# A change to a kernel

A Trainium2 kernel in Tile. Each change is traced through the code before it is run; then its result is given, and at the end why.

## The inputs

From the reference program:

~~~python
D_MODEL = 1024
BATCH = 1
SEQ = 256
DEPTH = 4
CHUNK = 64
N_MIXERS = 3
N_RET = (DEPTH + 2) // 3
N_CONV = (DEPTH + 1) // 3
N_SB = DEPTH // 3
RET_HEADS = 4
RET_DK = D_MODEL // RET_HEADS
RET_DV = 2 * D_MODEL // RET_HEADS
ROPE_BASE = 10000.0
CONV_WIDTH = 31
SB_HEADS = 16
SB_DH = D_MODEL // SB_HEADS
SB_BLOCK = 128
D_FF = 4 * D_MODEL
EPS = 1e-6
kernel_name = "hybrid_ret_conv_stickbreak_trunk"
_drawn_inputs = setup_inputs
def setup_inputs(seed: int = 0) -> dict:
    key = jax.random.key(seed)
    ks = iter(jax.random.split(key, 32))
    f32 = jnp.float32
    def nrm(shape, scale):
        return jax.random.normal(next(ks), shape, f32) * scale
    def gain(shape):
        return 1.0 + 0.02 * jax.random.normal(next(ks), shape, f32)
    D = D_MODEL
    return {
        "x": jax.random.normal(next(ks), (BATCH, SEQ, D), f32),
        "norm_mix": gain((DEPTH, D)),
        "norm_ffn": gain((DEPTH, D)),
        "ret_w_in": nrm((N_RET, D, 6 * D), D ** -0.5),
        "ret_q_norm": gain((N_RET, RET_DK)),
        "ret_k_norm": gain((N_RET, RET_DK)),
        "ret_gn_w": gain((N_RET, 2 * D)),
        "ret_gn_b": nrm((N_RET, 2 * D), 0.01),
        "ret_w_out": nrm((N_RET, 2 * D, D), (2 * D) ** -0.5),
        "conv_pw1_w": nrm((N_CONV, D, 2 * D), D ** -0.5),
        "conv_pw1_b": nrm((N_CONV, 2 * D), 0.01),
        "conv_dw_w": nrm((N_CONV, CONV_WIDTH, D), CONV_WIDTH ** -0.5),
        "conv_dw_b": nrm((N_CONV, D), 0.01),
        "conv_ln_w": gain((N_CONV, D)),
        "conv_ln_b": nrm((N_CONV, D), 0.01),
        "conv_pw2_w": nrm((N_CONV, D, D), D ** -0.5),
        "conv_pw2_b": nrm((N_CONV, D), 0.01),
        "sb_w_in": nrm((N_SB, D, 3 * D), D ** -0.5),
        "sb_q_norm": gain((N_SB, SB_DH)),
        "sb_k_norm": gain((N_SB, SB_DH)),
        "sb_w_out": nrm((N_SB, D, D), D ** -0.5),
        "ffn_w1": nrm((DEPTH, D, D_FF), D ** -0.5),
        "ffn_w2": nrm((DEPTH, D_FF, D), D_FF ** -0.5),
        "final_norm": gain((D,)),
    }
def setup_inputs(seed=0):
    import zlib
    import numpy as np
    out = dict(_drawn_inputs(seed))
    spreads = {}
    factors = {'ret_q_norm': 3.941,
     'ret_k_norm': 3.81,
     'ret_gn_w': 3.886,
     'ret_gn_b': 7.832,
     'conv_pw1_b': 8.0,
     'conv_dw_b': 5.859,
     'conv_ln_w': 5.426,
     'conv_ln_b': 8.0,
     'conv_pw2_b': 7.444,
     'sb_q_norm': 28.374,
     'sb_k_norm': 27.884,
     'final_norm': 8.431}
    for name, (base, spread) in spreads.items():
        noise = np.random.default_rng([zlib.crc32(name.encode()), seed]).standard_normal(out[name].shape)
        drawn = base * np.exp(spread * noise) if base else spread * noise
        out[name] = __import__('jax').numpy.asarray(drawn.astype(out[name].dtype))
    for name, factor in factors.items():
        out[name] = (out[name] * factor).astype(out[name].dtype)
    return out
~~~

## The kernel

This version passes the check below. Parts that the changes do not touch are left out, as marked.

~~~python
import numpy as np
from contextlib import ExitStack
import concourse.bass as bass
import concourse.tile as tile
from concourse import mybir
from concourse._compat import with_exitstack
F32 = mybir.dt.float32
F32R = mybir.dt.float32r
I32 = mybir.dt.int32
AF = mybir.ActivationFunctionType
ALU = mybir.AluOpType
AX = mybir.AxisListType
P = 128
D = 1024
S = 256
DFF = 4096
DEPTH = 4
NM = 3
RH = 4
DK = 256
DV = 512
CH = 64
CW = 31
CW0 = 25
SH = 16
DH = 64
EPS = 1e-6
DST = 6
SB_ORDER = (
    "p00 p01 r p02 p03 p10 n0 p11 p12 p13 u0 t0 p20 n1 l0 s0 p21 p22 w02 p23 n2 w00 u1 t1 p30 l1 p31 p32 s1"
    " w01 w12 p33 w10 u2 t2 w11 v00 n3 l2 s2 v01 v02 w22 v03 u3 t3 w20 v10 l3 v11 s3 w21 v12 w32 v13 w31 w30"
    " m0 m1",
    "m2 m3",
)
PET = (2, 3, 4, 5, 6, 7)
DVT = (0, 1)
NG = 8
HW = S + NG - 1
SW = P + NG // 2 - 1
HL = S + CW
RAWW = 8 * HW
MANUAL = {mybir.EngineType.DVE, mybir.EngineType.PE, mybir.EngineType.Pool, mybir.EngineType.Activation}
NEG = -1e30
OUT_ORDER = [(kb, p) for g in (0, 2) for kb in range(4) for p in (g, g + 1)]
def _b_pair(name, l, c0, nkb):
    return [(name, l, "b", kb, c0) for kb in range(nkb)]
def _plan():
    u = []
    for i in range(DEPTH):
        kind, j = i % NM, i // NM
        if kind == 0:
            for h in range(RH):
                if i == h == 0:
                    u += [("ret_w_in", j, "qk", kb, 0) for kb in range(4)]
                    continue
                u += _b_pair("ret_w_in", j, h * DK, 2)
                u += _b_pair("ret_w_in", j, D + h * DK, 2)
            for h in range(RH):
                u += [("ret_w_in", j, "a", kb, 2 * D + h * DV) for kb in range(4)]
            for h in range(RH):
                u += [("ret_w_in", j, "a", kb, 4 * D + h * DV) for kb in range(4)]
            u += [("ret_w_out", j, "b", kb, p * 256) for kb, p in OUT_ORDER]
        elif kind == 1:
            for p in range(4):
                u += _b_pair("conv_pw1_w", j, D + p * 256, 2)
                u += _b_pair("conv_pw1_w", j, p * 256, 2)
            for kb in range(2):
                for p in range(4):
                    u += [("conv_pw2_w", j, "b", kb, p * 256)]
        else:
            for b in range(4):
                u += [("sb_w_in", j, "qk", kb, b * 256) for kb in range(4)]
            for c in range(2):
                u += [("sb_w_in", j, "a", kb, 2 * D + c * 512) for kb in range(4)]
            for kb in range(2):
                for p in range(4):
                    u += [("sb_w_out", j, "b", kb, p * 256)]
        for p in range(16):
            u += _b_pair("ffn_w1", i, p * 256, 2)
        if i + 1 < DEPTH:
            for p in range(4):
                u += _b_pair("ffn_w2", i, p * 256, 8)
        else:
            for c in range(2):
                u += [("ffn_w2", i, "a", kb, c * 512) for kb in range(16)]
    return u
PLAN = _plan()
NUNIT = len(PLAN)
UPC = 2
NCHUNK = NUNIT // UPC
def _pack_weights(inp):
    out = np.empty((NCHUNK, P, UPC * 1024), np.float32)
    for n, (name, l, kind, kb, c0) in enumerate(PLAN):
        w = inp[name][l]
        nk, nc_ = (4, 256) if kind == "b" else (2, 512)
        blk = w[kb * nk * P : (kb + 1) * nk * P]
        if kind == "qk":
            blk = np.concatenate([blk[:, c0 : c0 + 256], blk[:, D + c0 : D + c0 + 256]], axis=1)
        else:
            blk = blk[:, c0 : c0 + nc_]
        o = out[n // UPC, :, (n % UPC) * 1024 : (n % UPC + 1) * 1024]
        o.reshape(P, nk, nc_)[...] = blk.reshape(nk, P, nc_).transpose(1, 0, 2)
    return out
def _param_cols():
    off, cols = 0, {}
    def add(key, n):
        nonlocal off
        cols[key] = off
        off += n
    add("norm_mix", DEPTH * 8)
    add("norm_ffn", DEPTH * 8)
    for j in range(2):
        add(("rq", j), 2)
        add(("rk", j), 2)
    add("pw1b", 16)
    add("dww", len(DVT) * CW)
    add("dwp", 3 * len(PET) * 16)
    add("dwb", 8)
    add("lnw", 8)
    add("lnb", 8)
    add("pw2b", 8)
    add("sq", 1)
    add("sk", 1)
    return cols, off
PCOL, NPCOL = _param_cols()
NP0 = 2 * DEPTH * 8
def _pack_params(inp):
    out = np.zeros((P, NPCOL), np.float32)
    def put(key, vec):
        v = vec.reshape(-1, P).T
        out[:, PCOL[key] : PCOL[key] + v.shape[1]] = v
    put("norm_mix", inp["norm_mix"])
    put("norm_ffn", inp["norm_ffn"])
    for j in range(2):
        put(("rq", j), inp["ret_q_norm"][j])
        put(("rk", j), inp["ret_k_norm"][j])
    put("pw1b", inp["conv_pw1_b"][0])
    dw = inp["conv_dw_w"][0]
    for i, t in enumerate(DVT):
        out[:, PCOL["dww"] + i * CW : PCOL["dww"] + (i + 1) * CW] = dw[:, t * P : (t + 1) * P].T
    for i, t in enumerate(PET):
        for f in range(3):
            for g in range(NG // 2):
                for s in range(4):
                    w = NG * s + 2 * g + f - 1
                    if 0 <= w < CW:
                        o = PCOL["dwp"] + (f * len(PET) + i) * 16 + g * 4
                        out[32 * s : 32 * s + 32, o : o + 4] = dw[w, t * P : (t + 1) * P].reshape(4, 32).T
    put("dwb", inp["conv_dw_b"][0])
    put("lnw", inp["conv_ln_w"][0])
    put("lnb", inp["conv_ln_b"][0])
    put("pw2b", inp["conv_pw2_b"][0])
    out[:DH, PCOL["sq"]] = inp["sb_q_norm"][0]
    out[DH:, PCOL["sq"]] = inp["sb_q_norm"][0]
    out[:DH, PCOL["sk"]] = inp["sb_k_norm"][0]
    out[DH:, PCOL["sk"]] = inp["sb_k_norm"][0]
    return out
def _const_cols():
    off, cols = 0, {}
    for key, n in [
        ("id", P), ("neg", P), ("U", P), ("m1", P), ("sc", 4), ("o32", 32), ("id32", 32), ("sel", 4),
        ("cos", S), ("sin", S), ("D", RH * 384),
    ]:
        cols[key] = off
        off += n
    return cols, off
CCOL, NCCOL = _const_cols()
def _consts():
    out = np.zeros((P, NCCOL), np.float32)
    def put(key, a):
        out[:, CCOL[key] : CCOL[key] + a.shape[1]] = a
    r = np.arange(P)
    put("id", np.eye(P))
    put("neg", np.where(r[:, None] >= r[None, :], NEG, 0.0))
    put("U", np.where(r[:, None] >= r[None, :], -1.0, 0.0))
    put("m1", np.full((P, P), -1.0))
    put("o32", np.full((P, 32), 1 / DK))
    put("id32", np.tile(np.eye(32), (4, 1)))
    put("sel", (r[:, None] // 32 == np.arange(4)[None, :]) / 32)
    put("sc", np.tile(np.array([[1 / 1024, 1 / 512, 1 / 256, 1 / 128]]), (P, 1)))
    half = DK // 2
    inv = np.float32(10000.0) ** (-np.arange(half, dtype=np.float32) / np.float32(half))
    ang = (np.arange(S, dtype=np.float32)[None, :] * inv[:, None].astype(np.float32)).astype(np.float32)
    put("cos", np.cos(ang.astype(np.float64)))
    put("sin", np.sin(ang.astype(np.float64)))
    t = np.arange(S)
    key, tok = t[:, None], t[None, :]
    same = key // CH == tok // CH
    for h in range(RH):
        lg = np.log(1.0 - 2.0 ** (-5.0 - h))
        m = np.where(same, np.exp(lg * np.abs(tok - key)), np.where(key < tok, np.exp(lg * (tok - key)), 0.0))
        out[:, CCOL["D"] + h * 384 : CCOL["D"] + h * 384 + 256] = m[:P]
        out[:, CCOL["D"] + h * 384 + 256 : CCOL["D"] + (h + 1) * 384] = m[P:, P:]
    return out
def v3(ap, a, b):
    return ap.rearrange("p (a b) -> p a b", a=a, b=b)
class Trunk:
    def __init__(self, ctx, tc, xT, w, prm, cst, fin, gn, out):
        self.tc, self.nc = tc, tc.nc
        self.w_d, self.out_d, self.x_d, self.fin_d, self.gn_d = w, out, xT, fin, gn
        pool = lambda name, bufs, **k: ctx.enter_context(tc.tile_pool(name=name, bufs=bufs, **k))
        self.cp = pool("cp", 1)
        self.raw = pool("raw", 3)
        self.wp = pool("wp", 5)
        self.zp = pool("zp", 1)
        self.big = pool("big", 36)
        self.t2 = pool("t2", 10)
        self.colp = pool("colp", 3)
        self.bc = pool("bc", 2)
        self.prp = pool("prp", 3)
        self.dram = pool("dram", 2, space=bass.MemoryType.DRAM)
        self.acc_p = pool("acc", 4, space=bass.MemoryType.PSUM)
        self.mis_p = pool("mis", 4, space=bass.MemoryType.PSUM)
        self.n = 0
        self.un = 0
        self.rawt = None
        nc = self.nc
        self.prm0 = self.cp.tile([P, NP0], F32, name="prm0", tag="prm0")
        self.prm = self.cp.tile([P, NPCOL - NP0], F32, name="prm", tag="prm")
        self.cst = self.cp.tile([P, NCCOL], F32, name="cst", tag="cst")
        self.rawt = self.raw.tile([P, RAWW], F32, name="raw0", tag="raw")
        self.raw1 = self.raw.tile([P, RAWW], F32, name="raw1", tag="raw")
        self.ones = self.tmp().bitcast(mybir.dt.bfloat16)[:, :512]
        nc.gpsimd.memset(self.ones, 1.0)
        self.warm(11)
        self.x = []
        for p in range(4):
            t = self.cp.tile([P, 512], F32, name=f"x{p}", tag=f"x{p}")
            nc.sync.dma_start(t, xT[:, p * 512 : (p + 1) * 512])
            self.x.append(t)
            if p == 0:
                nc.sync.dma_start(self.prm0, prm[:, :NP0])
            s = slice((p % 2) * 1024, (p % 2 + 1) * 1024)
            nc.sync.dma_start((self.rawt, self.raw1)[p // 2][:, s], w[p // 2][:, s])
        n = CCOL["D"]
        nc.sync.dma_start(self.cst[:, :n], cst[:, :n])
        nc.sync.dma_start(self.prm, prm[:, NP0:])
        self.cst_d = cst
        self.id = self.c("id", P)
    def warm(self, n):
        ps = self.mis()
        for _ in range(n):
            self.tc.keep_in_program_order(
                self.nc.tensor.matmul(ps, self.ones[:, :P], self.ones, start=True, stop=True, skip_group_check=True)
            )
    def nm(self, s):
        self.n += 1
        return f"{s}_{self.n}"
    def c(self, key, n, o=0):
        return self.cst[:, CCOL[key] + o : CCOL[key] + o + n]
    def p(self, key, o=0, n=1):
        a = PCOL[key] + o
        return self.prm0[:, a : a + n] if a < NP0 else self.prm[:, a - NP0 : a - NP0 + n]
    def sc(self, k):
        return self.c("sc", 1, {1024: 0, 512: 1, 256: 2, 128: 3}[k])
    def acc(self):
        return self.acc_p.tile([P, 512], F32, name=self.nm("acc"), tag="acc")
    def mis(self):
        return self.mis_p.tile([P, 512], F32, name=self.nm("mis"), tag="mis")
    def bigt(self, dt=F32):
        return self.big.tile([P, 512], dt, name=self.nm("big"), tag="big")
    def tmp(self, n=512, dt=F32):
        return self.t2.tile([P, 4 * SW], dt, name=self.nm("t2"), tag="t2")[:, :n]
    def col(self, n, tag):
        return self.colp.tile([P, n], F32, name=self.nm(tag), tag=tag)
    def unit(self, key):
        return self.unit_lo(self.unit_hi(key))
    def unit_hi(self, key):
        nc = self.nc
        assert PLAN[self.un] == key, (PLAN[self.un], key)
        o = self.un % UPC
        if o == 0 and self.un:
            self.rawt = self.raw1
            if self.un > UPC:
                self.rawt = self.raw.tile([P, RAWW], F32, name=self.nm("raw"), tag="raw")
                n = 1024 if self.un < 4 * UPC else UPC * 1024
                for o in range(0, UPC * 1024, n):
                    nc.sync.dma_start(self.rawt[:, o : o + n], self.w_d[self.un // UPC][:, o : o + n])
            i = self.un // UPC - DST
            if 0 <= i < RH:
                n = CCOL["D"] + i * 384
                self.tc.keep_in_program_order(nc.sync.dma_start(self.cst[:, n : n + 384], self.cst_d[:, n : n + 384]))
        o = self.un % UPC
        src = self.rawt[:, o * 1024 : (o + 1) * 1024]
        hi = self.wp.tile([P, 1024], F32R, name=self.nm("wh"), tag="wh")
        lo = self.wp.tile([P, 1024], F32R, name=self.nm("wl"), tag="wl")
        n = 512 if self.un < 2 * UPC else 1024
        cuts = [slice(i, i + n) for i in range(0, 1024, n)]
        for s in cuts:
            nc.scalar.copy(hi[:, s], src[:, s])
        self.un += 1
        return hi, lo, src, cuts
    def unit_lo(self, u):
        hi, lo, src, cuts = u
        for s in cuts:
            self.nc.vector.tensor_sub(lo[:, s], src[:, s], hi[:, s])
        return hi, lo
    def unit_raw(self, key, tag, eng=None):
        n = PLAN.index(key)
        o = n % UPC * 1024
        t = self.wp.tile([P, 1024], F32, name=self.nm(tag), tag=tag)
        (eng or self.nc.sync).dma_start(t, self.w_d[n // UPC][:, o : o + 1024])
        return t
    def table(self, name):
        self.tc.keep_in_program_order(self.nc.scalar.preload_act_table_set(name))
    def split(self, src, eng="act"):
        nc = self.nc
        o = self.bigt(F32R)
        (nc.scalar.copy if eng == "act" else nc.vector.tensor_copy)(o[:, :S], src)
        nc.vector.tensor_sub(o[:, S:], src, o[:, :S])
        return o
    def rsqrt(self, m, n, tag):
        nc = self.nc
        y = self.col(n, tag + "y")
        t = self.col(n, tag + "t")
        nc.vector.tensor_scalar(
            out=y.bitcast(I32), in0=m.bitcast(I32), scalar1=-0.5, scalar2=1597463007.0, op0=ALU.mult, op1=ALU.add
        )
        nc.vector.tensor_mul(t, y, y)
        nc.vector.scalar_tensor_tensor(out=t, in0=t, scalar=-1.0, in1=m, op0=ALU.mult, op1=ALU.mult)
        nc.vector.scalar_tensor_tensor(out=t, in0=t, scalar=10.0 / 3, in1=t, op0=ALU.add, op1=ALU.mult)
        nc.vector.scalar_tensor_tensor(out=y, in0=t, scalar=5.0, in1=y, op0=ALU.add, op1=ALU.mult)
        nc.vector.tensor_mul(t, y, y)
        nc.vector.scalar_tensor_tensor(out=t, in0=t, scalar=-27.0 / 1024, in1=m, op0=ALU.mult, op1=ALU.mult)
        nc.vector.scalar_tensor_tensor(out=y, in0=t, scalar=0.5625, in1=y, op0=ALU.add, op1=ALU.mult)
        return y
    def colsum(self, dst, src, sc, start=True, stop=True):
        return self.nc.tensor.matmul(dst, src, sc, start=start, stop=stop, skip_group_check=True)
    def bcast(self, cols, tag, bufs=2, keep=False):
        nc = self.nc
        ps = self.mis()
        for t in range(2):
            mm = nc.tensor.matmul(
                ps[:, t * P : (t + 1) * P], cols[:, t : t + 1].to_broadcast([P, P]), self.id, start=True, stop=True
            )
            if keep:
                self.tc.keep_in_program_order(mm)
        b = self.bc.tile([P, S], F32, name=self.nm(tag), tag=tag, bufs=bufs)
        nc.scalar.copy(b, ps[:, :S])
        return b
    def bcast_1(self, c, out):
        nc = self.nc
        ps = self.mis()
        nc.tensor.matmul(ps[:, :P], c.to_broadcast([P, P]), self.id, start=True, stop=True)
        nc.scalar.copy(out, ps[:, :P])
    def b2(self, b):
        return b.unsqueeze(1).to_broadcast([P, 2, S])
    def norm_begin(self):
        self.z = [None] * 8
        self.sq = None
    def norm_pair(self, p, wkey, wo, sq=True):
        nc = self.nc
        x = self.x[p]
        if wkey is not None:
            for j in range(2):
                s = slice(j * S, (j + 1) * S)
                wc = self.p(wkey, wo + 2 * p + j)
                z = self.zp.tile([P, 512], F32R, name=self.nm("z"), tag=f"z{2 * p + j}")
                nc.scalar.activation(out=z[:, :S], in_=x[:, s], func=AF.Copy, scale=wc)
                nc.vector.scalar_tensor_tensor(
                    out=z[:, S:], in0=x[:, s], scalar=wc, in1=z[:, :S], op0=ALU.mult, op1=ALU.subtract
                )
                self.z[2 * p + j] = z
        if sq:
            self.norm_sq(p)
    def norm_sq(self, p):
        nc = self.nc
        q = self.tmp()
        nc.scalar.activation(out=q, in_=self.x[p], func=AF.Square)
        if self.sq is None:
            self.sq = q
        else:
            a = self.tmp()
            (nc.vector if p == 3 and self.quick else nc.gpsimd).tensor_add(a, self.sq, q)
            self.sq = a
    def norm_r(self, halves=True):
        nc = self.nc
        sq, n = self.sq, 2
        if halves:
            sq, n = sq[:, :S], 1
            nc.gpsimd.tensor_add(sq, sq, self.sq[:, S:])
        ps = self.mis()
        for t in range(2):
            for j in range(n):
                self.colsum(ps[:, t : t + 1], sq[:, j * S + t * P : j * S + (t + 1) * P], self.sc(1024), j == 0, j == n - 1)
        m = self.col(2, "rm")
        nc.vector.tensor_scalar(out=m, in0=ps[:, :2], scalar1=EPS, scalar2=None, op0=ALU.add)
        self.r = self.rsqrt(m, 2, "r")
        self.r2 = self.col(2, "r2")
        nc.vector.tensor_mul(self.r2, self.r, self.r)
    def norm_rb(self):
        nc = self.nc
        sq = self.sq[:, :S]
        nc.gpsimd.tensor_add(sq, sq, self.sq[:, S:])
        ps = self.mis()
        nc.tensor.matmul(ps[:, :S], self.c("m1", P), sq, start=True, stop=True)
        b = self.bc.tile([P, S], F32, name=self.nm("rb"), tag="rb")
        nc.vector.tensor_scalar(out=b, in0=ps[:, :S], scalar1=-1.0 / D, scalar2=EPS, op0=ALU.mult, op1=ALU.add)
        nc.vector.reciprocal(out=b, in_=b)
        return b
    def zs(self, k):
        return self.z[k]
    def mm_b(self, ps, w, acts, k0, first, last, before=None):
        nc = self.nc
        wh, wl = v3(w[0], 4, 256), v3(w[1], 4, 256)
        for kk in range(4):
            if before is not None:
                before(kk)
            a = acts(k0 + kk)
            ah, al = a[:, :S], a[:, S:]
            for m in range(2):
                o = ps[:, m * S : (m + 1) * S]
                cs = slice(m * P, (m + 1) * P)
                st = first and kk == 0 and m == 0
                en = last and kk == 3
                kw = dict(skip_group_check=True)
                nc.tensor.matmul(o, wh[:, kk, cs], ah, start=st, stop=False, **kw)
                nc.tensor.matmul(o, wh[:, kk, cs], al, start=False, stop=False, **kw)
                nc.tensor.matmul(o, wl[:, kk, cs], ah, start=False, stop=en, **kw)
    def mm_w(self, ps, w, acts, k0, first, last, keep=False, before=None):
        nc = self.nc
        wh, wl = v3(w[0], 4, 256), v3(w[1], 4, 256)
        kw = dict(skip_group_check=True)
        for kk in range(4):
            if before is not None:
                before(k0 + kk)
            a = acts(k0 + kk)
            for m in range(2):
                cs = slice(m * P, (m + 1) * P)
                mm = nc.tensor.matmul(ps[m][:, :S], wl[:, kk, cs], a[:, :S], start=first and kk == 0, stop=False, **kw)
                if keep:
                    self.tc.keep_in_program_order(mm)
                self.tc.keep_in_program_order(
                    nc.tensor.matmul(ps[m], wh[:, kk, cs], a, start=False, stop=last and kk == 3, **kw)
                )
    def pair_b(self, name, l, c0, acts, nkb=2):
        ps = self.acc()
        for kb in range(nkb):
            w = self.unit((name, l, "b", kb, c0))
            self.mm_b(ps, w, acts, kb * 4, kb == 0, kb == nkb - 1)
        return ps
    def pair_w(self, name, l, c0, acts, nkb=2, **keep):
        nc = self.nc
        ps = [self.acc(), self.acc()]
        for kb in range(nkb):
            w = self.unit((name, l, "b", kb, c0))
            self.mm_w(ps, w, acts, kb * 4, kb == 0, kb == nkb - 1, **keep)
        return self.sum_w(ps)
    def pair_x(self, name, l, c0, acts, nkb, x, rb):
        nc = self.nc
        ps, pe = [self.acc(), self.acc()], self.mis()
        def onto(a):
            t = self.tmp()
            nc.vector.tensor_mul(v3(t, 2, S), v3(a, 2, S), self.b2(rb))
            nc.vector.tensor_add(x, x, t)
        for kb in range(nkb):
            w = self.unit((name, l, "b", kb, c0))
            if kb < nkb - 2:
                self.mm_w(ps, w, acts, kb * 4, kb == 0, kb == nkb - 3, keep=True)
            else:
                if kb == nkb - 2:
                    onto(self.sum_w(ps))
                self.mm_b(pe, w, acts, kb * 4, kb == nkb - 2, kb == nkb - 1)
        onto(pe)
    def sum_w(self, ps):
        nc = self.nc
        o = self.tmp()
        for m in range(2):
            s = slice(m * S, (m + 1) * S)
            nc.scalar.copy(o[:, s], ps[m][:, S:])
            nc.vector.tensor_add(o[:, s], ps[m][:, :S], o[:, s])
        return o
    def pairs_qk(self, name, l, c0):
        nc = self.nc
        ps = [[self.acc(), self.acc()], [self.mis(), self.mis()]]
        kw = dict(skip_group_check=True)
        for kb in range(4):
            w = self.unit((name, l, "qk", kb, c0))
            wh, wl = v3(w[0], 2, 512), v3(w[1], 2, 512)
            for kk, e in ((0, 0), (0, 1), (1, 0), (1, 1)) if kb < 3 else ((0, 0), (1, 0), (0, 1), (1, 1)):
                k = kb * 2 + kk
                z = self.zs(k)
                for m in range(2):
                    cs = slice(e * 256 + m * P, e * 256 + (m + 1) * P)
                    o = ps[e][m]
                    nc.tensor.matmul(o, wh[:, kk, cs], z, start=k == 0, stop=False, **kw)
                    nc.tensor.matmul(o[:, :S], wl[:, kk, cs], z[:, :S], start=False, stop=k == 7, **kw)
        return [self.sum_w(ps[0]), self.sum_w(ps[1])]
    def res_pairs(self, name, l, acts, nkb, group, evac, before=None):
        for g in range(4 // group):
            ps = [self.acc() for _ in range(group)]
            for kb in range(nkb):
                if before is not None:
                    before(kb)
                for p in range(group):
                    w = self.unit((name, l, "b", kb, (g * group + p) * 256))
                    self.mm_b(ps[p], w, acts, kb * 4, kb == 0, kb == nkb - 1)
                    if kb == nkb - 1:
                        evac(g * group + p, ps[p])
    def ffn(self, i, nxt):
# ... lines 501 to 503 left out
        def act(ps):
            t = self.tmp()
            if last:
                nc.vector.scalar_tensor_tensor(
                    out=v3(t, 2, S), in0=v3(ps, 2, S), scalar=0.0, in1=self.b2(rb[0]), op0=ALU.max, op1=ALU.mult
                )
            else:
                nc.scalar.activation(out=t, in_=ps, func=AF.Relu)
            s = self.tmp()
            nc.scalar.activation(out=s, in_=t, func=AF.Square)
            h.extend((self.split(s[:, :S], "dve"), self.split(s[:, S:], "dve")))
        def factor(k):
            if k == (2 if last else 0):
                rb.append(self.bcast(self.r, "rb", keep=True) if last else self.norm_rb())
                for x in held:
                    act(x)
        held = []
        for p in range(16):
            pw = ("ffn_w1", i, p * 256, self.zs)
            if last and p < 2:
                held.append(self.pair_b(*pw))
            else:
                at = p == 2
                act(self.pair_w(*pw, keep=p >= (2 if last else 4), before=factor if at else None))
            if last and p == 0:
                with self.tc.high_priority():
                    self.norm_r(False)
# ... lines 531 to 545 left out
    def final(self, i, acts):
# ... lines 547 to 550 left out
        for c in range(2):
            nc.sync.dma_start(gain[c], self.fin_d[:, c * 512 : (c + 1) * 512])
        rows = []
        f = self.cp.tile([P, 24], F32, name="fin", tag="fin")
        for c in range(2):
# ... lines 556 to 565 left out
            for kb, kk, t in steps:
# ... lines 567 to 569 left out
                a = acts(kb * 2 + kk)
                s, sl = slice(t * P, (t + 1) * P), slice(S + t * P, S + (t + 1) * P)
                for n, (l, r) in enumerate(((a[:, s], wh), (a[:, s], wl), (a[:, sl], wh))):
                    self.tc.keep_in_program_order(nc.tensor.matmul(
                        ps[t], l, r[:, kk], start=False, stop=kb * 2 + kk == 31 and n == 2, **kw
                    ))
            if c == 0:
                for t in range(2):
                    q, g, sm = self.tmp(), self.tmp(), f[:, t : t + 1]
                    nc.scalar.activation(out=q, in_=ps[t], func=AF.Square, accum_out=sm)
                    nc.vector.tensor_mul(g, ps[t], gain[c])
                    rows.append(g)
                    for k, a in ((2, 1.0), (4, -0.5)):
                        nc.vector.tensor_scalar(
# ... lines 584 to 586 left out
        with self.tc.manual_schedule(engines={mybir.EngineType.DVE, mybir.EngineType.Activation}):
            for t in range(2):
# ... lines 589 to 600 left out
                nc.scalar.activation(out=rows[t], in_=rows[t], func=AF.Copy, scale=yt)
                r = slice(t * P, (t + 1) * P)
                nc.sync.dma_start(self.out_d[r, 512:], g)
                (nc.scalar if t else nc.sync).dma_start(self.out_d[r, :512], rows[t])
    def retention(self, j, nxt):
        nc = self.nc
# ... lines 607 to 611 left out
        for h in range(RH):
            for isk in range(2):
                if j == h == 0:
                    if not isk:
                        first = self.pairs_qk("ret_w_in", j, 0)
                    ps = first[isk]
                else:
                    ps = (self.pair_w if j else self.pair_b)("ret_w_in", j, isk * D + h * DK, self.zs)
# ... lines 620 to 622 left out
                for e in range(2):
                    s = slice(e * S, (e + 1) * S)
                    nc.scalar.activation(
                        out=g[:, s], in_=ps[:, s], func=AF.Copy, scale=self.p(("rk" if isk else "rq", j), e)
                    )
                if not isk:
                    sst.append(self.bigt())
                nc.gpsimd.tensor_add(sst[h][:, isk * S : (isk + 1) * S], sq[:, :S], sq[:, S:])
                if j == h == isk == 0:
# ... lines 632 to 641 left out
                nc.vector.tensor_add(o[:, S:], ms[:, :S], mc[:, S:])
                (k if isk else q).append(o)
        sr, sm = self.mis(), self.tmp()
        for h in (3, 0, 1, 2):
# ... lines 646 to 672 left out
        for h in range(RH):
# ... lines 674 to 678 left out
            for t in range(2):
                raw, sm = self.tmp(), self.col(1, "vs")
                nc.scalar.activation(out=raw, in_=pv[t], func=AF.Copy, accum_out=sm)
                mu = self.col(1, "vm")
                nc.vector.tensor_scalar(out=mu, in0=sm, scalar1=1.0 / DV, scalar2=None, op0=ALU.mult)
                nc.vector.tensor_scalar(out=raw, in0=raw, scalar1=mu[:, 0:1], scalar2=None, op0=ALU.subtract)
                vh, vl = self.bigt(F32R), self.bigt(F32R)
                nc.scalar.copy(vh, raw)
                nc.vector.tensor_sub(vl, raw, vh)
                vt += [vh, vl]
            v.append(vt)
            ps = self.mis()
            for e in range(2):
# ... lines 692 to 706 left out
            nc.vector.tensor_sub(a1[:, P : 2 * P], a[1], a1[:, :P])
            A.append((self.split(a[0]), a1))
        y = []
        for h in range(RH):
# ... lines 711 to 731 left out
            G = self.col(2, "G")
            nc.vector.tensor_mul(G, rs, fh)
            gn = [self.bigt() for _ in range(2)]
            for n in range(2):
                o = ((j * RH + h) * 2 + n) * DV
                nc.sync.dma_start(gn[n], self.gn_d[:, o : o + DV])
            pg = [self.acc(), self.acc()]
            for kb in range(4):
# ... lines 740 to 764 left out
    def out_begin(self, nxt, bias=None):
        nc = self.nc
        self.norm_begin()
        def evac(p, ps):
            x = self.x[p]
            if bias is None:
                nc.vector.tensor_add(x, ps, x)
            else:
                for f in range(2):
                    s = slice(f * S, (f + 1) * S)
                    xs = x[:, s].rearrange("p (a e) -> p e a", e=2)
                    nc.vector.scalar_tensor_tensor(
                        out=xs, in0=v3(ps[:, s], 2, P), scalar=self.p(bias, 2 * p + f), in1=xs, op0=ALU.add, op1=ALU.add,
                    )
            self.norm_pair(p, *nxt)
        return evac
    def out_proj(self, name, l, y, nkb, group, nxt, bias=None, before=None):
        self.res_pairs(name, l, lambda k: y[k], nkb, group, self.out_begin(nxt, bias), before)
    def mm_a(self, ps, w, kb):
        nc = self.nc
        wh, wl = v3(w[0], 2, 512), v3(w[1], 2, 512)
        for kk in range(2):
            k = kb * 2 + kk
            z = self.zs(k)
            zh, zl = z[:, :S], z[:, S:]
            for t in range(2):
                s = slice(t * P, (t + 1) * P)
                nc.tensor.matmul(ps[t], zh[:, s], wh[:, kk], start=k == 0, stop=False, skip_group_check=True)
                nc.tensor.matmul(ps[t], zh[:, s], wl[:, kk], start=False, stop=False, skip_group_check=True)
                nc.tensor.matmul(ps[t], zl[:, s], wh[:, kk], start=False, stop=k == 7, skip_group_check=True)
    def conv(self, j, nxt):
# ... lines 796 to 799 left out
        strip, h4, hs4 = {}, {}, {}
        n = len(PET) * 16
        v0, v1, v2 = (self.p("dwp", f * n, n) for f in range(3))
        nc.gpsimd.tensor_sub(v2, v1, v2)
        nc.gpsimd.tensor_sub(v1, v1, v0)
        for i, d in enumerate(PET):
            strip[d] = []
            for v in (v0, v1, v2):
# ... lines 808 to 811 left out
                )
                strip[d].append(o)
        def spread(d0, step):
            t = self.raw.tile([P, RAWW], F32, name=self.nm("raw"), tag="raw")
            for d in range(d0, d0 + 2, step):
                rows = self.dram.tile([step, 4, 32, HL], F32, name=self.nm("hd"), tag=f"hd{step}")
                for i in range(step):
                    nc.sync.dma_start(rows[i].rearrange("j c u -> (j c) u"), hc[d + i][:, :HL])
                o, n = (d - d0) * 4 * HW, step * 4
                for s in range(4):
                    last = nc.sync.dma_start(
                        v3(t[32 * s : 32 * s + 32, o : o + n * HW], n, HW),
                        rows.rearrange("i j c u -> c (i j) u")[:, :, NG * s : NG * s + HW],
# ... lines 825 to 828 left out
        def gate_in(p, pg):
            u, sg = self.tmp(), self.tmp()
            nc.vector.tensor_mul(v3(u, 2, S), v3(pg, 2, S), self.b2(rb))
            for f in range(2):
                s = slice(f * S, (f + 1) * S)
                nc.scalar.activation(out=sg[:, s], in_=u[:, s], func=AF.Sigmoid, bias=self.p("pw1b", 8 + 2 * p + f))
            return sg
        def glu(p, pa, sg):
            va = self.tmp()
            nc.vector.tensor_mul(v3(va, 2, S), v3(pa, 2, S), self.b2(rb))
            for f in range(2):
                s = slice(f * S, (f + 1) * S)
                o = self.bigt()
                nc.gpsimd.memset(o[:, :CW], 0.0)
                nc.vector.scalar_tensor_tensor(
                    out=o[:, CW : CW + S], in0=va[:, s], scalar=self.p("pw1b", 2 * p + f), in1=sg[:, s],
                    op0=ALU.add, op1=ALU.mult,
                )
                hc.append(o)
        def pairsum(d):
            hs4[d] = self.tmp(4 * SW)
            e = v3(h4[d], 4, HW)[:, :, : 2 * SW].rearrange("p j (k e) -> p j k e", e=2)
            nc.gpsimd.tensor_add(v3(hs4[d], 4, SW), e[:, :, :, 0], e[:, :, :, 1])
        def hs(h, o=0):
            return slice(o + h * P, o + (h + 1) * P)
        tap = lambda t, w: hc[t][:, w + 1 : w + 1 + S]
        byhalf = lambda a: a.rearrange("p (a e) -> p e a", e=2)
# ... lines 856 to 860 left out
        r0, r1 = halves(self.mis(), S), halves(self.bigt(), S)
        def tap_dve(t, w, a, first):
            if first:
                nc.vector.tensor_scalar(out=a, in0=tap(t, w), scalar1=wc(t, w), scalar2=None, op0=ALU.mult)
            else:
                nc.vector.scalar_tensor_tensor(out=a, in0=tap(t, w), scalar=wc(t, w), in1=a, op0=ALU.mult, op1=ALU.add)
        def tap_pool(t, w, a, first):
            pr = a if first else self.prp.tile([P, S], F32, name=self.nm("pr"), tag="pr")
            if w:
                nc.scalar.activation(out=pr, in_=tap(t, w), func=AF.Copy, scale=wc(t, w))
            else:
                nc.scalar.activation(out=pr, in_=tap(t, w), func=AF.Identity, scale=wc(t, w), bias=db(t))
            if not first:
                nc.gpsimd.tensor_add(a, a, pr)
        pw1 = [(c + p * 256, kb) for p in range(4) for c in (D, 0) for kb in range(2)]
        w = {}
        def fetch(n):
            if n < len(pw1):
                w[n] = self.unit(("conv_pw1_w", j, "b", pw1[n][1], pw1[n][0]))
        key = lambda kb, p: ("conv_pw2_w", j, "b", kb, p * 256)
        at = [0, 0]
        def taps(n, m):
            for k, (tap_, t, r, c) in enumerate(((tap_dve, 0, r0, n), (tap_pool, 1, r1, m))):
                for x in range(at[k], min((CW0, CW)[t], at[k] + c)):
                    tap_(t, x, r[x % 2], x < 2)
                at[k] += c
        def taps_0(a, b):
            for x in range(a, b):
                tap_pool(0, x, r1[0], x == CW0)
        with self.tc.manual_schedule(engines={mybir.EngineType.PE, mybir.EngineType.DVE}):
            for n in range(4):
                fetch(n)
            for n in range(16):
# ... lines 894 to 912 left out
                if n == 3:
                    fetch(6)
                if part == 1 and p:
                    sg = gate_in(p, pg)
                if part == 3 and p < 3:
                    glu(p, pa, sg)
        self.un = PLAN.index(key(1, 0))
        pb = {}
        def taps_pe(d, f, gs=range(NG // 2)):
# ... lines 922 to 937 left out
        L = {}
        lnb, lnr = (self.bc.tile([P, S], F32, name=self.nm(k), tag=k, bufs=1) for k in ("lnb", "lnr"))
        def square(d, *h):
            s = hs(h[0]) if h else slice(0, S)
            nc.scalar.activation(out=cc[d][:, S:][:, s], in_=cc[d][:, s], func=AF.Square)
        def stats(h, *ds):
            if ("st", h) not in L:
                L["st", h] = self.mis()
            for d in ds:
                o = 32 * (d % 4)
                nc.tensor.matmul(
                    L["st", h][o : o + 32, :S], self.c("o32", 32), v3(cc[d], 2, S)[:, :, hs(h)],
                    start=d < 4, stop=d >= 4, **kw,
                )
        def stats_out(h):
            L["sm", h] = self.tmp(S)
            nc.scalar.copy(L["sm", h], L["st", h][:, :S])
            L["sc", h] = self.mis()
        def cols(h):
            for e in range(2):
                self.colsum(L["sc", h][:, e : e + 1], L["sm", h][:, hs(e)], self.sc(128), e == 0, True)
        def mean_in(h):
            L["mc", h] = self.col(1, "lnc")
            nc.vector.tensor_copy(L["mc", h], L["sc", h][:, :1])
        def mean_out(h):
            self.bcast_1(L["mc", h], lnb[:, hs(h)])
        def scale_in(h):
            mc, m2, m = L["mc", h], self.col(1, "lnm2"), self.col(1, "lnm")
            nc.vector.tensor_mul(m2, mc, mc)
            nc.vector.scalar_tensor_tensor(
                out=m, in0=L["sc", h][:, 1:2], scalar=EPS, in1=m2, op0=ALU.add, op1=ALU.subtract
            )
            L["rs", h] = self.rsqrt(m, 1, "v")
        def scale_out(h):
            self.bcast_1(L["rs", h], lnr[:, hs(h)])
        def sum_1():
            nc.gpsimd.tensor_add(v3(cc[1][:, :S], 2, P), byhalf(r1[0]), byhalf(r1[1]))
        def shift_a():
            L["ps"] = self.mis()
            for t in range(2):
                self.colsum(L["ps"][:, t : t + 1], cc[1][:, t * P : (t + 1) * P], self.sc(128))
        def shift_b():
            L["s0"] = self.col(2, "lns")
            nc.vector.tensor_copy(L["s0"], L["ps"][:, :2])
        def shift_bb():
            L["s"] = self.bcast(L["s0"], "Gb")
        def shift_c():
            nc.gpsimd.tensor_sub(cc[1][:, :S], cc[1][:, :S], L["s"])
        def fin_0(a, b):
            c = v3(cc[0][:, :S], 2, P)
            nc.vector.scalar_tensor_tensor(
                out=c, in0=byhalf(a), scalar=db(0), in1=v3(L["s"], 2, P), op0=ALU.add, op1=ALU.subtract
            )
            nc.vector.tensor_add(c, c, byhalf(b))
        def fin_1():
            c = v3(cc[0][:, :S], 2, P)
            nc.vector.tensor_add(c, c, byhalf(r1[0]))
        def fin_a(d, f, h=None):
            t, src = slice(0, S) if h is None else hs(h), pb[d, f]
            n = 2 if h is None else 1
            nc.vector.scalar_tensor_tensor(
                out=v3(cc[d][:, t], n, P), in0=src.unsqueeze(1).to_broadcast([P, n, P]), scalar=db(d),
                in1=v3(L["s"][:, t], n, P), op0=ALU.add, op1=ALU.subtract,
            )
        def fin_b(d, f, h, sq=True):
            c = cc[d][:, hs(h)]
            nc.vector.tensor_add(c, c, pb[d, f])
            if sq:
                square(d, h)
        def swish_mean(t, *ds):
            for d in ds:
                c = cc[d][:, t]
                nc.vector.tensor_sub(c, c, lnb[:, t])
        def swish(t, *ds, fn=None):
            for d in ds:
                c = cc[d][:, t]
                nc.vector.tensor_mul(c, c, lnr[:, t])
                ak = dict(in_=c, func=AF.Silu, scale=self.p("lnw", d), bias=self.p("lnb", d))
                if fn is not None:
                    nc.scalar.activation(out=fn(d), **ak)
                nc.scalar.activation(out=c, **ak)
        y = {}
        def swish_hl(*ds):
            def hi(d):
                y[d] = self.bigt(F32R)
                return y[d][:, :S]
            a = slice(0, S)
            swish(a, ds[0], fn=hi)
            for d, e in zip(ds, ds[1:] + (None,)):
                if e is not None:
                    swish(a, e, fn=hi)
                nc.vector.tensor_sub(y[d][:, S:], cc[d][:, a], y[d][:, a])
        def mm_h(p, kks, h):
            for kk in kks:
                w = v3(W[p], 4, 256)
                for m in range(2):
                    nc.tensor.matmul(
                        ps[p][:, m * S : (m + 1) * S][:, hs(h)], w[:, kk, m * P : (m + 1) * P], cc[kk][:, hs(h)],
                        start=kk == m == h == 0, stop=False, **kw,
                    )
        with self.tc.manual_schedule(engines=MANUAL):
            glu(3, pa, sg)
            spread(6, 1)
            W = []
            def fetch_w():
                p = len(W)
                W.append(self.unit_raw(key(0, p), ("wh", "wl")[p % 2], nc.scalar))
            pairsum(2)
            sum_1()
# ... lines 1047 to 1139 left out
            for p in range(4):
                mm_h(p, range(4), 1)
            swish_mean(slice(0, S), 4, 5, 6, 7)
            swish_hl(4, 5, 6, 7)
            W1 += [self.unit(key(1, p)) for p in (2, 3)]
# ... lines 1145 to 1148 left out
    def stick(self, j, nxt):
# ... lines 1150 to 1152 left out
        Ur, m1r, idr, negr = (self.cp.tile([P, P], F32R, name=f"{k}r", tag=f"{k}r") for k in ("U", "m1", "id", "neg"))
        for t, key in ((Ur, "U"), (m1r, "m1"), (idr, "id"), (negr, "neg")):
            nc.vector.tensor_copy(t, self.c(key, P))
        G = {}
        def proj(b, kb):
            if kb == 0:
                G["p", b] = self.acc(), self.acc()
            w = self.unit(("sb_w_in", j, "qk", kb, b * 256))
            self.mm_a(G["p", b], w, kb)
        def rnorm():
            self.norm_r(False)
            G["r64"], G["rr"] = self.col(2, "r64"), self.col(4, "rr")
            nc.vector.tensor_scalar(out=G["r64"], in0=self.r2, scalar1=1.0 / DH, scalar2=None, op0=ALU.mult)
            rr = v3(G["rr"], 2, 2)
            nc.vector.tensor_scalar(out=rr[:, :, 0], in0=self.r, scalar1=DH ** -0.5, scalar2=None, op0=ALU.mult)
            nc.vector.tensor_copy(rr[:, :, 1], self.r)
# ... lines 1169 to 1189 left out
        def trans(b, isk=1):
# ... lines 1191 to 1199 left out
            if not isk:
                G["f", b] = f = self.bigt()
                nc.gpsimd.memset(f, 0.0)
                for e in range(2):
                    r = slice(e * DH, (e + 1) * DH)
                    nc.scalar.activation(
                        out=v3(f[r, e * S : (e + 1) * S], 2, P), in_=v3(pt, 2, S)[r, :, P:], func=AF.Copy,
                        scale=self.p("sq")[r],
                    )
        def logits(b):
# ... lines 1210 to 1219 left out
            def mask(z):
                n = z.shape[1]
                nc.tensor.matmul(z, idr, negr.unsqueeze(1).to_broadcast([P, n, P]), start=False, stop=True, **kw)
            mask(v3(zb[2], 4, P))
            for pr in range(2):
                for e in range(2):
                    r = slice(e * DH, (e + 1) * DH)
                    nc.tensor.matmul(
                        zb[e][:, pr * S : (pr + 1) * S], kT[r, pr * S : pr * S + P], qT[r, pr * S : (pr + 1) * S],
# ... lines 1229 to 1232 left out
        def soft(b):
            zb = G["z", b]
            for i in (2, 0, 1):
                ab, ex, ln, l = self.tmp(), self.tmp(), self.tmp(), self.tmp()
                nc.scalar.activation(out=ab, in_=zb[i], func=AF.Abs)
                nc.scalar.activation(out=ex, in_=ab, func=AF.Exp, scale=-1.0)
                nc.scalar.activation(out=ln, in_=ex, func=AF.Ln, bias=1.0)
                nc.vector.scalar_tensor_tensor(out=l, in0=zb[i], scalar=0.0, in1=ln, op0=ALU.max, op1=ALU.add)
                lh, ll = self.bigt(F32R), self.bigt(F32R)
                nc.vector.tensor_copy(lh, l)
                nc.vector.tensor_sub(ll, l, lh)
                G["l", b, i] = lh, ll
        def weights(b, i):
            zb = G["z", b]
            for x in G["l", b, i]:
                nc.tensor.matmul(zb[i], Ur, x, start=False, stop=True, **kw)
            if i < 2:
                o = v3(zb[i], 2, S)[:, :, P:]
                for x in G["l", b, 2]:
                    nc.tensor.matmul(o, m1r, v3(x[:, i * S : (i + 1) * S], 2, P), start=False, stop=True, **kw)
            G["A", b, i] = self.bigt()
            nc.scalar.activation(out=G["A", b, i], in_=zb[i], func=AF.Exp)
        def values(cb, kb):
            if kb == 0:
                G["pv", cb] = self.acc(), self.acc()
            pv = G["pv", cb]
            w = self.unit(("sb_w_in", j, "a", kb, 2 * D + cb * 512))
            self.mm_a(pv, w, kb)
            if kb == 3:
                for t in range(2):
                    G["v", cb, t] = self.bigt()
                    nc.scalar.activation(out=G["v", cb, t], in_=pv[t], func=AF.Copy, scale=self.r[:, t : t + 1])
        def mix(b):
            A = [G["A", b, i] for i in range(3)]
            yb = self.mis()
            for h in range(4):
                pr, e = divmod(h, 2)
                hd = b * 4 + h
                vs = slice((hd % 8) * DH, (hd % 8 + 1) * DH)
                o = yb[e * DH : (e + 1) * DH, pr * S : (pr + 1) * S]
                nc.tensor.matmul(
# ... lines 1274 to 1280 left out
        table = {
            "p": proj, "r": rnorm, "n": norm, "u": lambda b: trans(b, 0), "t": trans, "l": logits, "s": soft, "w": weights, "v": values, "m": mix
        }
        def go(steps):
            for step in steps.split():
                table[step[0]](*(int(c) for c in step[1:]))
        def between(kb):
            if kb == 1:
                go(SB_ORDER[1])
# ... lines 1290 to 1292 left out
    def run(self):
        self.table("silu_and_others")
        self.quick = False
        self.norm_begin()
        for p in range(4):
            self.norm_pair(p, "norm_mix", 0, False)
        for i in range(DEPTH):
            kind, j = i % NM, i // NM
            self.quick = False
            (self.retention, self.conv, self.stick)[kind](j, ("norm_ffn", i * 8))
            self.quick = (i + 1) % NM == 1
            self.ffn(i, ("norm_mix", (i + 1) * 8) if i + 1 < DEPTH else None)
@with_exitstack
def trunk_kernel(ctx: ExitStack, tc: tile.TileContext, *args):
    Trunk(ctx, tc, *args).run()
def kernel(**inputs):
    import concourse.bacc as _bacc
    from concourse.bass_utils import run_bass_kernel_spmd as _run
    inp = {k: np.asarray(a) for k, a in inputs.items()}
    xT = np.ascontiguousarray(inp["x"][0].T.reshape(8, P, S).transpose(1, 0, 2).reshape(P, 8 * S))
    arrays = {
        "in_x": xT,
        "in_w": _pack_weights(inp),
        "in_prm": _pack_params(inp),
# ... lines 1317 to 1326 left out
    args = [
        nc.dram_tensor(n, a.shape, mybir.dt.from_np(a.dtype), kind="ExternalInput").ap() for n, a in arrays.items()
    ]
    args.append(nc.dram_tensor("out_0", (S, D), F32, kind="ExternalOutput").ap())
    with tile.TileContext(nc, schedule_with_timeline_sim=True) as tc:
        trunk_kernel(tc, *args)
    r = _run(nc, [arrays], core_ids=[0])
# ... lines 1334 to 1336 left out
~~~

## The check

Each version is built for the chip and then run in the instruction-level simulator with its race detector on. The run must end, and the outputs must be finite and agree with the reference within bounds. A version can fail by a data race, a semaphore race, a deadlock, NaN or inf, wrong values, a read of memory that it has not written, or a refusal by the build. The simulator fills memory that was never written with NaN and refuses most reads of bytes that still belong to an earlier tile. Tile gives a tile its slot at its first write; tiles of one tag take their slots in the order in which the code first writes them, while other ready work may be reordered; a deadlock over slots is found when the kernel is built. The race detector takes semaphore waits and drains, with what follows from them, as order. Queue order serves between TensorE's matmuls and transposes, except in the row-tile case below; on another engine it does not order a compute instruction's write after an earlier compute instruction's read, whatever the distance. It also counts as data races, when nothing orders them, two engines on one PSUM bank and 32-partition quadrant, reads included; two matmuls from different row tiles of one tiling mode into one bank and quadrant; and two Pool instructions in which different Q7 cores both read or both write the same 16 partitions, the cores being counted from each operand's start partition. A wait on an engine's compute instruction covers its earlier compute instructions. Most reads of SBUF or PSUM bytes last written under another tensor's name are refused, padding included.

## Change 1, to the kernel above

~~~diff
--- before.py
+++ after.py
@@ -222,19 +222,17 @@
         self.raw1 = self.raw.tile([P, RAWW], F32, name="raw1", tag="raw")
         self.ones = self.tmp().bitcast(mybir.dt.bfloat16)[:, :512]
         nc.gpsimd.memset(self.ones, 1.0)
-        self.warm(11)
-        self.x = []
-        for p in range(4):
-            t = self.cp.tile([P, 512], F32, name=f"x{p}", tag=f"x{p}")
-            nc.sync.dma_start(t, xT[:, p * 512 : (p + 1) * 512])
-            self.x.append(t)
-            if p == 0:
-                nc.sync.dma_start(self.prm0, prm[:, :NP0])
+        self.warm(9)
+        self.x = [self.cp.tile([P, 512], F32, name=f"x{p}", tag=f"x{p}") for p in range(4)]
+        nc.scalar.dma_start(self.prm0, prm[:, :NP0])
+        nc.sync.dma_start(self.x[0], xT[:, :512])
+        for s in (slice(0, 512), slice(512, 1024)):
+            nc.sync.dma_start(self.rawt[:, s], w[0][:, s])
+        for p in range(1, 4):
+            nc.sync.dma_start(self.x[p], xT[:, p * 512 : (p + 1) * 512])
             s = slice((p % 2) * 1024, (p % 2 + 1) * 1024)
             nc.sync.dma_start((self.rawt, self.raw1)[p // 2][:, s], w[p // 2][:, s])
-        n = CCOL["D"]
-        nc.sync.dma_start(self.cst[:, :n], cst[:, :n])
-        nc.sync.dma_start(self.prm, prm[:, NP0:])
+        self.prm_d = prm
         self.cst_d = cst
         self.id = self.c("id", P)
     def warm(self, n):
@@ -276,6 +274,10 @@
                 n = 1024 if self.un < 4 * UPC else UPC * 1024
                 for o in range(0, UPC * 1024, n):
                     nc.sync.dma_start(self.rawt[:, o : o + n], self.w_d[self.un // UPC][:, o : o + n])
+            if self.un == 2 * UPC:
+                n = CCOL["D"]
+                nc.sync.dma_start(self.cst[:, :n], self.cst_d[:, :n])
+                nc.sync.dma_start(self.prm, self.prm_d[:, NP0:])
             i = self.un // UPC - DST
             if 0 <= i < RH:
                 n = CCOL["D"] + i * 384
~~~

### Trace

**Step 1. The diff in order.**
- `warm(11)` becomes `warm(9)`: two fewer warm-up matmuls into one `mis` PSUM tile.
- The four x tiles (tags `x0` to `x3`, pool `cp`) are created together in a list.
- `prm0` is loaded from `nc.scalar`, no longer from `nc.sync`.
- `x[0]` is loaded first. The first 1024 columns of `rawt` then arrive as two 512-column DMAs.
- The loop over p = 1..3 loads the other x tiles and the other weight halves.
- The loads of `cst[:, :n]` and `prm` leave the constructor, which keeps `self.prm_d` instead.
- `unit_hi` gains a block under `if self.un == 2 * UPC:` that loads `cst[:, :n]` and `prm`.

No pool tag, shape or semaphore is added.

**Step 2. Warm-up.** Each matmul in `warm` runs with `start=True, stop=True` on `self.ones`, which the unchanged memset writes. The loop makes 9 trips where it made 11, each overwriting the same [128, 512] output. Nothing printed reads that tile. The count feeds no index, so this closes.

**Step 3. x and prm0.** `self.x[p]` keeps shape [P, 512] and its own tag. Trip p = 0 is now the explicit `xT[:, :512]`; p = 1 takes 512:1024 and p = 3 takes 1536:2048. The whole of xT is covered once.

`prm0` takes `prm[:, :NP0]` with NP0 = 2·4·8 = 64 columns. Is the scalar queue legal for it? The Trainium skill's DMA page lists plain loads from ACT as hardware-generated DMAs, and there is no cast here. The first reader is `norm_pair`, through `self.p("norm_mix", ...)` in `run`, after the constructor. The write precedes the read in the code, under the same tile, so Tile orders the pair.

**Step 4. First weight chunks.** `UPC` is 2, so a chunk has 2048 columns.
- The explicit loop writes `rawt` 0:512 and 512:1024 from `w[0]`.
- p = 1: `s` is 1024:2048, index p // 2 = 0, so `rawt` from `w[0]`.
- p = 2: `s` is 0:1024, index 1, so `raw1` from `w[1]`.
- p = 3: `s` is 1024:2048, `raw1` from `w[1]`.

The first unit's cuts are `n = 512 if self.un < 2 * UPC`, that is 0:512 and 512:1024, which match the two DMAs. All of chunks 0 and 1 is written before units 0 to 3 are read, so this closes too.

**Step 5. When does the new block in `unit_hi` run?** It stands inside `if o == 0 and self.un:`.
- un = 0: the outer test is false.
- un = 1: o = 1, false.
- un = 2: the outer test is true and `rawt = raw1`; 2 is not 4, so no load.
- un = 3: o = 1, false.
- un = 4: a third raw tile is taken. With `n = 1024`, since 4 < 8, two DMAs fill it. The new test is then true, and `cst[:, :n]` and `prm` are loaded.

The inner loop overwrites `o`, but `o = self.un % UPC` is computed again before `src` is cut. `n` is set again to 1024 or 512 before it is used for cuts. The later D loads start at `CCOL["D"]`, so they do not overlap the block's `:n`. The variables close. The question left is which code runs before un = 4.

**Step 6. Which unit is number 4?** In `_plan`, i = 0 gives kind 0. For h = 0 the branch `if i == h == 0` adds four `"qk"` units, numbers 0 to 3, and continues. For h = 1, `_b_pair("ret_w_in", j, h * DK, 2)` follows, so PLAN[4] is `("ret_w_in", 0, "b", 0, 256)`.

`unit_hi` asserts `PLAN[self.un] == key`. The call that consumes number 4 is therefore the one with c0 = 256. In `retention` it comes from `(self.pair_w if j else self.pair_b)("ret_w_in", j, isk * D + h * DK, self.zs)` with j = 0, h = 1, isk = 0. That call does not exist in the h = 0 trip.

Could a left-out line consume unit 4 earlier? The `pair_b` call at h = 1 would then fail the assert, because `un` would already be past 4. Left-out lines are also the same before and after the change, so none of them can load from the new `prm_d`.

**Step 7. What reads prm during h = 0?** With j = h = isk = 0, `first = self.pairs_qk("ret_w_in", j, 0)` takes units 0 to 3 and leaves un = 4, with the test in `unit_hi` not yet met. Then comes:

`nc.scalar.activation(out=g[:, s], in_=ps[:, s], func=AF.Copy, scale=self.p(("rk" if isk else "rq"), j), e)` in effect, the key being `("rq", 0)`.

`norm_mix` and `norm_ffn` take 32 columns each, so `PCOL[("rq", 0)]` is 64. In `p`, the test `a < NP0` is 64 < 64, false. The operand is `self.prm[:, 0:1]`, then `self.prm[:, 1:2]` for e = 1. It lies in `prm`, not `prm0`.

For isk = 1 at h = 0 no unit is called either, since `ps = first[isk]`. The key `("rk", 0)` starts at column 68, after two columns each for rq0 and rk0 are counted: rq0 is 64, rk0 is 66.

**Step 8. Correction.** The last figure of step 7 is wrong. `add(("rq", j), 2)` puts rq0 at 64 and rk0 at 66, so the operand is `self.prm[:, 2:3]`, then `3:4`. It is still `prm`, so the argument stands.

**Step 9. Can Tile's ordering rescue these reads?** Tile derives its edges from the order in which the code writes the accesses. Four `activation` instructions of h = 0 read `prm` columns 0 to 3 before the only DMA into `prm` is written, at h = 1. No read-after-write edge runs from that DMA to them. The edge that exists points the other way: the DMA, as a later write, waits for the earlier reads. The scale is thus taken from bytes nobody has written. The constructor's load, which formerly stood ahead, is gone.

In addition, `prm` takes its slot only at its first write, so at these reads the tile has no written contents at all. This is certain on every schedule.

**Step 10. `cst` in the same interval.** `self.id = self.c("id", P)` only forms a view, which is harmless. The `cos`, `sin` and `sc` columns now also arrive at un = 4. Their use in h = 0 would lie in left-out lines of `retention`, so no claim is made there. From h = 1 on, `cst` and `prm` are written before later reads in code order.

**Step 11. Weighing.** The x, `prm0` and weight-chunk moves close. The deferral of `prm` does not: the q and k scales of head 0 read it one head before its load. That should be met as a read of memory never written. If it were let through, the NaN fill would enter head 0's q and k. A builder objection or a slot cycle is a lesser possibility, since the tile is read before its first write. The forecast is failure by an unwritten read.

Verdict before the run: it reads memory that it has not written, or goes out of bounds (chance of passing: 4 in 100).

### Result

The version read memory that it had not written, or went out of bounds.

~~~text
RuntimeError: Attempt to read data for sbuf tensor prm_91 (id: 7) accessed memory that's uninitialized
~~~

## Trying a fix

Steps 7 to 9 found this: `prm_91` is the tile `prm`, read by head 0's scales before unit 4 loads it. The new block must run within `pairs_qk`, units 0 to 3; `un == UPC` does. `cst` moves along, as head 0 likely reads it.

~~~diff
--- before.py
+++ after.py
@@ -275,5 +275,5 @@
                 for o in range(0, UPC * 1024, n):
                     nc.sync.dma_start(self.rawt[:, o : o + n], self.w_d[self.un // UPC][:, o : o + n])
-            if self.un == 2 * UPC:
+            if self.un == UPC:
                 n = CCOL["D"]
                 nc.sync.dma_start(self.cst[:, :n], self.cst_d[:, :n])
~~~

At unit 2 the outer test holds, so both loads are written inside `pairs_qk`, ahead of head 0's scales, and Tile makes those reads wait. They still follow x and the first two weight chunks. No tile, tag or slot is added, and `n` and `o` are set again before use. The remaining risk is a left-out line of `retention` that reads `cst` before unit 2; none of the printed lines does. A pass is likely. Chance of passing: 92 in 100.

The patched version passed the check.

The run confirms that the read is cured: the loads now precede head 0's scales. The patched version was not run on a chip. "must run within `pairs_qk`" is too strong: the constructor would serve too. That head 0 reads `cst` was a guess at left-out lines, so the need to move that load is unproven. Given up is the deferral of `cst` and `prm` past chunk 2; the rest of the change stays.

## Why change 1 failed

Tile orders a read only after writes that stand ahead of it in the code; a load written later waits for the read instead. The printed code puts head 0's read ahead of the load, and the message names the tile. Before the change, the constructor's load of `prm` stood ahead of every use. A chip would scale head 0's q and k by whatever SBUF held: the code settles that no load is ordered before the read; not run on a chip.

The trace in hindsight. Steps 5 to 9 decided it.

Step 7 is false in "starts at column 68": `("rk", 0)` starts at 66. Step 8 corrects it, but is itself false in "The last figure of step 7 is wrong": the last figure there is 66, which is right, and the wrong one is 68. Step 7 also misplaces a bracket in its quotation, `self.p(("rk" if isk else "rq"), j), e)`; the code has `self.p(("rk" if isk else "rq", j), e)`.

Step 6's "none of them can load from the new `prm_d`" holds: the diff adds that name in two places, where the constructor sets it and where `unit_hi` reads it, and both are printed.

Step 10 rightly left the `cos`, `sin` and `sc` reads of head 0 open, because those lines are left out. The patched version loads them at unit 2 as well, so its pass does not tell whether head 0 reads them. Step 11's doubt about a builder objection or slot cycle is settled: the failure was reported as a read of uninitialized memory.

To carry over. When a load is moved from set-up into a fetch that runs at a given unit number, map that number through the plan to the loop trip, and check that no read of the bytes it fills stands ahead of it in the code, in an earlier trip or earlier in the same one.
